# A change to a kernel

A Trainium2 kernel in Tile for eight cores. Each change is traced through the code before it is run; then its result is given, and at the end why.

## The inputs

From the reference program:

~~~python
D_MODEL = 1024
BATCH = 1
SEQ = 512
DEPTH = 1
MIX_WIDTH = D_MODEL
SSM_WIDTH = MIX_WIDTH // 2
ATTN_WIDTH = MIX_WIDTH - SSM_WIDTH
SSM_GROUP = 16
SSM_GROUPS = SSM_WIDTH // SSM_GROUP
SSM_STATE = 64
HEAD_DIM = 64
N_HEADS = ATTN_WIDTH // HEAD_DIM
IDX_HEADS = 8
IDX_DIM = 64
TOPK_MAX = 256
QBLOCK = 32
NUM_BUCKETS = 32
MAX_DISTANCE = 128
EPS = 1e-6
DT_MIN = 1e-3
DT_MAX = 1e-1
SPLITS = (SSM_WIDTH, SSM_WIDTH, ATTN_WIDTH, ATTN_WIDTH, ATTN_WIDTH, ATTN_WIDTH,
          IDX_HEADS * IDX_DIM, IDX_DIM, IDX_HEADS)
IN_WIDTH = 2 * SSM_WIDTH + 4 * ATTN_WIDTH + IDX_HEADS * IDX_DIM + IDX_DIM + IDX_HEADS
kernel_name = "hybrid_s5_dsa_parallel_heads"
~~~

The reference program's inputs, by name, type and shape, before any split over the cores:

~~~text
x: bfloat16 [1, 512, 1024]
c: bfloat16 [1, 1024]
rel_bias: bfloat16 [32, 8]
norm_g: bfloat16 [1, 1024]
w_ada: bfloat16 [1, 1024, 3072]
b_ada: bfloat16 [1, 3072]
w_in: bfloat16 [1, 1024, 3656]
q_gain: bfloat16 [1, 64]
k_gain: bfloat16 [1, 64]
a_re: bfloat16 [1, 32, 64]
a_im: bfloat16 [1, 32, 64]
log_dt: bfloat16 [1, 32]
b_re: bfloat16 [1, 32, 64, 16]
b_im: bfloat16 [1, 32, 64, 16]
c_re: bfloat16 [1, 32, 16, 64]
c_im: bfloat16 [1, 32, 16, 64]
d_skip: bfloat16 [1, 512]
w_glu: bfloat16 [1, 512, 512]
b_glu: bfloat16 [1, 512]
w_out: bfloat16 [1, 1024, 1024]
~~~

## The kernel

This version passes the check below. Parts that the changes do not touch are left out, as marked.

~~~python
import math
import ml_dtypes
import numpy as np
from concourse import bass, mybir
F32 = mybir.dt.float32
BF = mybir.dt.bfloat16
A = mybir.ActivationFunctionType
O = mybir.AluOpType
X = mybir.AxisListType.X
MESH = ("core_a", "core_b", "hbm")
GROUPS = [list(range(8))]
NEG = -1e30
MAGIC = 12582912.0
def input_shard_spec():
    return {
        "w_ada": (None, None, MESH),
        "b_ada": (None, MESH),
        "a_re": (None, MESH, None),
        "a_im": (None, MESH, None),
        "log_dt": (None, MESH),
        "b_re": (None, MESH, None, None),
        "b_im": (None, MESH, None, None),
# ... lines 23 to 48 left out
def kernel(tc, ins, outs):
# ... lines 50 to 60 left out
    with (
# ... lines 62 to 67 left out
        tc.tile_pool(name="dr", bufs=1, space=bass.MemoryType.DRAM) as dr,
        tc.manual_schedule(),
    ):
        def T(shape, dt, name):
            return sb.tile(shape, dt, name=name)
        def P(shape, dt, name):
            return pp.tile(shape, dt, name=name, tag="p")
        wz = T([128, 512], BF, "wz")
        v.memset(wz[:], 0.0)
        zt = pz.tile([128, 512], F32, name="zt")
        warm = zt[0:64, 384:512]
        def keep_warm(n, cols=128):
            for _ in range(n):
                t.matmul(warm[:, 0:cols], wz[:, 0:64], wz[:, 0:cols], start=True, stop=True)
# ... lines 82 to 87 left out
        vall = T([128, 8, 256], BF, "vall")
# ... lines 89 to 97 left out
        OH = T([33, 1024], BF, "OH")
        idf = T([128, 128], F32, "idf")
# ... lines 100 to 107 left out
        wR = T([128, 8, 256], BF, "wR")
        wr = w_in.rearrange("(k p) n -> p k n", p=128)
        def wcol(base):
            return wr[:, :, bass.ds(pid * 64 + base, 64)]
        are = T([128, 2], BF, "are")
# ... lines 113 to 118 left out
        dsk = T([128, 2], BF, "dsk")
        rb = T([33, 8], BF, "rb")
        gn = T([128, 1], BF, "gn")
# ... lines 122 to 128 left out
        slots = list(cc.sems)
        def bcast(pairs, kind, waits):
            r = slots.pop(0)
            n = 0
            for o_, i_ in pairs:
                if kind == "ag":
                    n += cc.remote_dma_broadcast_einops(o_, i_, remote_sem=r, repeat="R p f -> S p R f")
                else:
                    n += cc.remote_dma_broadcast_einops(o_, i_, remote_sem=r, rearrange="R p S f -> S p R f")
            cc.wait_inc(r, n, acquire=waits)
        def sl(ap):
            return ap.rearrange("p (S f) -> p S f", S=8)
# ... lines 141 to 167 left out
        one1 = T([1, 1], F32, "one1")
# ... lines 169 to 176 left out
        CL = T([128, 2, 2, 8, 32], BF, "CL")
# ... lines 178 to 210 left out
        NA = 9 + 128
        cyc = T([128, 2, 2, NA], F32, "cyc")
        cyr = T([128, 2, 2, NA], F32, "cyr")
        xT = T([128, 8, 512], BF, "xT")
        pts = [pl.tile([128, 4, 256], BF, name="pt", tag=f"L{kk}") for kk in range(4)]
        def xpose(i):
            for k in range(8):
                t.transpose(pts[i // 2 * 2 + k // 4][:, k % 4, 128 * (i % 2) : 128 * (i % 2) + 128], xs[:, i, 128 * k : 128 * k + 128], idb)
# ... lines 219 to 261 left out
        for j in range(4):
            sp.dma_start(out=dsk[32 * j : 32 * j + 32, :], in_=dkr)
        sp.dma_start(out=bgl[:], in_=ins["b_glu"][0].rearrange("(q p) -> p q", p=128))
        v.tensor_tensor(li[:], aim[:], dtt[:], O.mult)
        v.tensor_scalar(fr[:], li[:], 1.0 / (2 * math.pi), None, O.mult)
        v.tensor_scalar(ft[:], fr[:], MAGIC, MAGIC, O.add, O.subtract)
        v.tensor_tensor(fr[:], fr[:], ft[:], O.subtract)
        v.tensor_scalar(fr4[:], fr[:], 4.0, None, O.mult)
        v.tensor_scalar(ft4[:], fr4[:], MAGIC, MAGIC, O.add, O.subtract)
        v.tensor_tensor(fr4[:], fr4[:], ft4[:], O.subtract)
        def xt_evac(kk, half):
            c = slice(256 * half, 256 * half + 256)
            (s.copy if kk else v.tensor_copy)(xT[:, 4 * kk : 4 * kk + 4, c], pts[2 * half + kk][:])
        xpose(0)
        xoT = T([128, 8, 2, 64], BF, "xoT")
# ... lines 277 to 279 left out
        xpose(1)
        mv = T([128, 24], F32, "mv")
        s8 = T([128, 8], F32, "s8")
        shl = T([128, 8, 2], BF, "shl")
        msq = T([128, 8, 2], BF, "msq")
        v.tensor_copy(msq[:, :, 0], mall[:, :, 3])
        v.tensor_copy(mv[:].rearrange("p (r j) -> p r j", r=8), mall[:, :, 0:3])
        v.tensor_tensor(msq[:, :, 1], mall[:, :, 3], msq[:, :, 0], O.subtract)
        v.scalar_tensor_tensor(s8[:], mv[:, 8:16], 1.0, gb[:, 0:8], O.add, O.mult)
        v.tensor_copy(shl[:, :, 0], mv[:, 0:8])
        v.tensor_tensor(shl[:, :, 1], mv[:, 0:8], shl[:, :, 0], O.subtract)
        pms = P([128, 512], F32, "pms")
        for r in range(8):
            for hl in range(2):
                t.matmul(pms[:, 64 * r : 64 * r + 64], msq[:, r, hl : hl + 1].to_broadcast([128, 128]), id2b[:], start=hl == 0, stop=hl == 1)
        xt_evac(0, 0)
        v.tensor_tensor(lr[:], are[:], dtt[:], O.mult)
        for q in range(2):
            v.tensor_scalar(mag[:, q, :], jv, lr[:, q : q + 1], None, O.mult)
            v.tensor_scalar(cyc[:, q, 0, 0:9], jv, fr[:, q : q + 1], None, O.mult)
            v.tensor_scalar(cyc[:, q, 0, 9:NA], iom, fr4[:, q : q + 1], None, O.mult)
        xpose(2)
        keep_warm(10)
        lnm = T([128, 512], F32, "lnm")
        s.activation(lnm[:], pms[:], A.Ln, scale=1.0 / 1024, bias=epsc[:])
        ivr = T([2, 512], F32, "ivr")
        s.activation(ivr[:], lnm[0:2, :], A.Exp, scale=0.5)
        xt_evac(1, 0)
        ivh = T([2, 512], BF, "ivh")
        s.copy(ivh[:], ivr[:])
        rsb = T([128, 512], F32, "rsb")
        s.activation(rsb[:], lnm[:], A.Exp, scale=-0.5)
        ivl = T([2, 512], BF, "ivl")
        iv2 = T([1, 512], F32, "iv2")
        s.activation(mag[:], mag[:], A.Exp)
        tri = T([128, 2, 2, NA], F32, "tri")
        ftab = dr.tile([8, 1024], BF, name="ftab")
        fsb = T([8, 1024], BF, "fsb")
        bst = T([128, 4, 512], BF, "bst")
        def window(row, nrows):
            base = ftab[row : row + 1, bass.ds(448 - pid * 64, 512)]
            return bass.AP(base.tensor, base.offset, [[1, 64], [2048, nrows], [1, 512]], runtime_checks=base.runtime_checks,
                           dep_tracking_offset=ftab[row : row + 1, 0:512].offset)
        wAh = T([128, 8, 136], BF, "wAh")
        wAl = T([128, 8, 136], BF, "wAl")
        wBh = T([128, 8, 128], BF, "wBh")
        wBl = T([128, 8, 128], BF, "wBl")
        wRs = T([128, 8, 256], BF, "wRs")
        def lo_part(w, hi, lo, k):
            v.scalar_tensor_tensor(lo[:, k, :], w[:, k, :], s8[:, k : k + 1], hi[:, k, :], O.mult, O.subtract)
        def brow_mm(w, n):
            pb = P([2, n], F32, "pb")
            for k in range(8):
                t.matmul(pb[:], shl[:, k, :], w[:, k, :], start=k == 0, stop=k == 7)
            return pb
        def brow_split(pb, n, name):
            bh = T([2, n], BF, name + "h")
            bl = T([2, n], BF, name + "l")
            v.tensor_copy(bh[:], pb[:])
            v.tensor_tensor(bl[:], pb[:], bh[:], O.subtract)
            return bh, bl
        def proj(ps, hi, lo, k):
            t.matmul(ps, hi[:, k, 0:128], xT[:, k, :], start=k == 0, stop=False)
            t.matmul(ps, lo[:, k, 0:128], xT[:, k, :], start=False, stop=False)
        def hi_pool(w, hi, k):
            g.tensor_scalar(hi[:, k, :], w[:, k, :], s8[:, k : k + 1], 1.0, O.mult, O.mult)
        pbA = brow_mm(wA, 136)
        for k in range(8):
            hi_pool(wA, wAh, k)
        psA2 = [pl.tile([128, 512], F32, name="psA", tag=f"L{half}") for half in range(2)]
        psA = [p_[:, 0:256] for p_ in psA2]
        def projA(k, half):
            for w in (wAh, wAl):
                t.matmul(psA[half], w[:, k, 0:128], xT[:, k, 256 * half : 256 * half + 256], start=k == 0 and w is wAh, stop=False)
        pbB = None
        for k in range(8):
            lo_part(wA, wAh, wAl, k)
# ... lines 357 to 361 left out
        xt_evac(1, 1)
        s.preload_act_table_set("silu_and_others")
        v.tensor_scalar(cyc[:, :, 1, :], cyc[:, :, 0, :], 0.25, None, O.add)
        v.tensor_scalar(cyr[:], cyc[:], MAGIC, MAGIC, O.add, O.subtract)
        v.tensor_tensor(cyc[:], cyc[:], cyr[:], O.subtract)
        for k in range(4):
            hi_pool(wB, wBh, k)
        g.tensor_tensor(ivl[:], ivr[:], ivh[:], O.subtract)
        for k in range(4, 8):
            hi_pool(wB, wBh, k)
        s.activation(tri[:], cyc[:], A.Sin, scale=6.283185)
        for h in range(2):
            s.copy(xoT[:, 4 * h : 4 * h + 4, :, :],
                   pxo[:, :, 64 * h : 64 * h + 64].rearrange("p i (o q) -> p i o q", o=1).to_broadcast([128, 4, 2, 64]))
        bAh, bAl = brow_split(pbA, 136, "bA")
        pbB = brow_mm(wB, 128)
        for k in range(8):
            projA(k, 1)
        for half in range(2):
            c = slice(256 * half, 256 * half + 256)
            t.matmul(psA[half], bAh[:, 0:128], ivh[:, c], start=False, stop=False)
            t.matmul(psA[half], bAl[:, 0:128], ivh[:, c], start=False, stop=False)
            t.matmul(psA[half], bAh[:, 0:128], ivl[:, c], start=False, stop=True)
        qih = T([64, 512], BF, "qih")
        qil = T([64, 512], BF, "qil")
        kis = T([128, 512], BF, "kis")
        kih = T([128, 512], BF, "kih")
        lo_part(wB, wBh, wBl, 0)
        lo_part(wB, wBh, wBl, 1)
        lo_part(wB, wBh, wBl, 2)
        lo_part(wB, wBh, wBl, 3)
        ivo = T([2, 2, 2, 64], BF, "ivo")
        for d in range(2):
            v.tensor_copy(ivo[:, 0, d, :], ivh[:, bass.ds(pidv * 64, 64)])
            v.tensor_copy(ivo[:, 1, d, :], ivl[:, bass.ds(pidv * 64, 64)])
        for half in range(2):
            c = slice(256 * half, 256 * half + 256)
            s.copy(qih[:, c], psA[half][0:64, :])
            v.tensor_tensor(qil[:, c], psA[half][0:64, :], qih[:, c], O.subtract)
        bcast([(ist[0:64], sl(qih[:])), (ist[64:128], sl(qih[:])), (ilo[0:64], sl(qil[:])), (ilo[64:128], sl(qil[:]))], "a2a", [ist[:], ilo[:]])
        for half in range(2):
            c = slice(256 * half, 256 * half + 256)
            s.copy(kih[64:128, c], psA[half][64:128, :])
            v.tensor_tensor(kis[64:128, c], psA[half][64:128, :], kih[64:128, c], O.subtract)
        for half in range(2):
            c = slice(256 * half, 256 * half + 256)
            s.copy(kis[0:64, c], psA[half][64:128, :])
        for k in range(4, 8):
            lo_part(wB, wBh, wBl, k)
        v.tensor_copy(wg[64:128, 0, 0:2], kis[64:128, 0:2])
        s.preload_act_table_set("natural_log_exp_and_others")
        rsP = T([128, 128], F32, "rsP")
        rsH = T([128, 256], F32, "rsH")
        lam = T([128, 2, 2, 9], F32, "lam")
        for i in range(2):
            g.tensor_tensor(lam[:, :, i, :], mag[:], tri[:, :, i, 0:9], O.mult)
        for h in range(2):
            g.tensor_copy(rsH[64 * h : 64 * h + 64, :], rsb[64 * h : 64 * h + 64, 256 * h : 256 * h + 256])
        for k in range(8):
            hi_pool(wR, wRs, k)
        psB = pl.tile([128, 512], F32, name="psB", tag="L3")
        pwq = P([128, 8], F32, "pwq")
        ivo_h = ivo[:, 0].rearrange("p o q -> p (o q)")
        ivo_l = ivo[:, 1].rearrange("p o q -> p (o q)")
        wq = T([128, 4], F32, "wq")
        dw = T([128, 4, 64], F32, "dw")
        for k in range(8):
            for hl in (wAh, wAl):
                t.matmul(pwq[:], xoT[:, k].rearrange("p o q -> p (o q)"), hl[:, k, 128:136], start=k == 0 and hl is wAh, stop=False)
        t.matmul(pwq[:], ivo_h, bAh[:, 128:136], start=False, stop=False)
        t.matmul(pwq[:], ivo_h, bAl[:, 128:136], start=False, stop=False)
        t.matmul(pwq[:], ivo_l, bAh[:, 128:136], start=False, stop=True)
        for k in range(4):
            proj(psB[:], wBh, wBl, k)
        bBh, bBl = brow_split(pbB, 128, "bB")
        v.tensor_copy(wq[0:64, :], pwq[0:64, 0::2])
        v.tensor_copy(wq[64:128, :], pwq[64:128, 1::2])
        for hp in range(4):
            v.tensor_scalar(dw[:, hp, :], id2[:], wq[:, hp : hp + 1], None, O.mult)
        lmn = T([128, 2, 9], F32, "lmn")
        nr = T([128, 2], F32, "nr")
        kre = T([128, 2], F32, "kre")
        kim = T([128, 2], F32, "kim")
        v.tensor_tensor(tm[:], are[:], are[:], O.mult)
        v.tensor_tensor(tm2[:], aim[:], aim[:], O.mult)
        v.tensor_tensor(den[:], tm[:], tm2[:], O.add)
        v.reciprocal(den[:], den[:])
        v.tensor_scalar(lmn[:], lam[:, :, 1, :], -1.0, None, O.mult)
        v.tensor_scalar(nr[:], lam[:, :, 1, 1], 1.0, None, O.subtract)
        v.tensor_tensor(tm[:], lam[:, :, 0, 1], aim[:], O.mult)
        v.tensor_tensor(kim[:], lam[:, :, 0, 1], are[:], O.mult)
        v.tensor_tensor(kre[:], nr[:], are[:], O.mult)
        v.tensor_tensor(tm2[:], nr[:], aim[:], O.mult)
        v.tensor_tensor(kre[:], kre[:], tm[:], O.add)
        v.tensor_tensor(kim[:], kim[:], tm2[:], O.subtract)
        v.tensor_tensor(kre[:], kre[:], den[:], O.mult)
        v.tensor_tensor(kim[:], kim[:], den[:], O.mult)
        def b3(ap, n):
            return ap.rearrange("p (q o) -> p q o", o=1).to_broadcast([128, 2, n])
        Bre = T([128, 2, 16], F32, "Bre")
        Bim = T([128, 2, 16], F32, "Bim")
# ... lines 463 to 467 left out
        g.tensor_tensor(t17[:], bre[:], b3(kim[:], 16), O.mult)
        g.tensor_tensor(Bre[:], Bre[:], t16[:], O.subtract)
        g.tensor_tensor(Bim[:], Bim[:], t17[:], O.add)
        def cb5(ap, n):
            return ap.rearrange("p (o c) -> p o c", o=1).to_broadcast([128, n, 16])
        def lb(src, lo_, n):
            return src[:, lo_ : lo_ + n].rearrange("p (j o) -> p j o", o=1).to_broadcast([128, n, 16])
        def powers(e, q, dst, j0, nj, blk0, x_re, x_im):
            for part in range(2):
                ta = sb.tile([128, 5, 16], F32, name="ta", tag=f"ta{e is g}", bufs=2)
                tb = sb.tile([128, 5, 16], F32, name="tb", tag=f"tb{e is g}", bufs=2)
                a1, a2 = (x_re, x_im) if part == 0 else (x_im, x_re)
                neg = part == 1 and dst is CL
                e.tensor_tensor(ta[:, 0:nj, :], lb(lmn[:, q] if neg else lam[:, q, 1], j0, nj), cb5(a1, nj), O.mult)
                e.tensor_tensor(tb[:, 0:nj, :], lb(lam[:, q, 0], j0, nj), cb5(a2, nj), O.mult)
                op = O.add if (part == 1 and dst is Gd) else O.subtract
                for h2 in range(2):
                    r_ = slice(64 * h2, 64 * h2 + 64)
# ... lines 486 to 490 left out
        for h in range(2):
            t.matmul(psS[64 * h : 64 * h + 64, :], J2[0:64, 0:64], cst[:, 256 * h : 256 * h + 256], start=True, stop=False)
        rls = []
        def diag(hp, last=False):
            for h in range(2):
                t.matmul(psS[64 * h : 64 * h + 64, :], dw[:, hp, :], rls[hp][:, 256 * h : 256 * h + 256], start=False, stop=last)
        for hp in range(4):
            pr = pl.tile([128, 512], F32, name="pr", tag=f"L{(2, 0, 1, 2)[hp]}")
            for lo in range(2):
                for h2 in range(2):
                    h = 2 * hp + h2
                    o_ = pr[64 * h2 : 64 * h2 + 64, :]
                    if lo == 0:
                        t.matmul(o_, ist[:, h, :], kis[:], start=True, stop=False)
                    else:
                        t.matmul(o_, ilo[:, h, :], kis[:], start=False, stop=True)
            rl = sb.tile([128, 512], F32, name="rl", tag="rl", bufs=4)
            rls.append(rl)
            if hp % 2 == 0:
                s.activation(rl[:], pr[:], A.Relu)
            else:
                v.tensor_scalar(rl[:], pr[:], 0.0, None, O.max)
            if hp >= 1:
                diag(hp - 1)
            if hp < 3:
                proj(psB[:], wBh, wBl, 4 + hp)
        diag(3, True)
        proj(psB[:], wBh, wBl, 7)
        t.matmul(psB[:], bBh[:], ivh[:], start=False, stop=False)
        t.matmul(psB[:], bBl[:], ivh[:], start=False, stop=False)
        t.matmul(psB[:], bBh[:], ivl[:], start=False, stop=True)
        sqB = T([128, 512], F32, "sqB")
        s.activation(sqB[:], psB[:], A.Square)
        s.activation(iv2[:], ivr[0:1, :], A.Square)
        pct = P([128, 2, 32], BF, "pct")
        t.transpose(pct[:, 0, :], crl[:], idb[0:32, 0:32])
        t.transpose(pct[:, 1, :], cil[:], idb[0:32, 0:32])
        Ct = T([128, 2, 2, 16], F32, "Ct")
        pbR = brow_mm(wR, 256)
        bRh = T([2, 256], BF, "bRh")
        sco = T([128, 256], F32, "sco")
        scw = T([128, 256], F32, "scw")
        v.tensor_tensor(sco[:], psS, rsH[:], O.mult)
        hlB = T([128, 2, 512], BF, "hlB")
        inv = T([128, 512], F32, "inv")
        qn = T([128, 512], F32, "qn")
        gsc = T([128, 1], F32, "gsc")
        vloc = T([128, 4, 64], BF, "vloc")
        WT = T([128, 2, 2, 128], BF, "WT")
        t1C = T([128, 512], F32, "t1C")
        thC = T([128, 512], F32, "thC")
        siC = T([128, 512], BF, "siC")
        Xs = T([128, 2, 2, 128], F32, "Xs")
        G_ = T([128, 2, 2, 128], F32, "G_")
        xc = T([128, 2, 2, 128], F32, "xc")
        xsn = T([128, 2, 2, 128], F32, "xsn")
        Xp = T([128, 2, 2, 128], F32, "Xp")
        yc = T([128, 2, 2, 128], F32, "yc")
        ysn = T([128, 2, 2, 128], F32, "ysn")
        Tm = T([128, 2, 128], BF, "Tm")
        dskf = T([128, 2], F32, "dskf")
        gbc = T([128, 512], F32, "gbc")
        ps = {}
        pLs = []
        fills = {}
        gaps = []
        def trig(q, i):
            return tri[:, q, i, 9:NA].rearrange("p (o m) -> p o m", o=1).to_broadcast([128, 2, 128])
        def at(r):
            def deco(f):
                fills.setdefault(r, []).append(f)
                return f
            return deco
        ps["q"] = P([128, 512], F32, "pq")
        t.matmul(ps["q"][:], c64[:], iv2[:], start=True, stop=False)
        t.matmul(ps["q"][:], blk1[:], sqB[:], start=False, stop=True)
        s.copy(bRh[:], pbR[:])
        s.copy(Ct[:].rearrange("p r q c -> p r (q c)"), pct[:])
        for j in range(4):
            s.copy(rsP[32 * j : 32 * j + 32, :], rsb[32 * j : 32 * j + 32, j::4])
        s.activation(inv[:], ps["q"][:], A.Ln, scale=1.0 / 64)
        s.activation(inv[:], inv[:], A.Exp, scale=-0.5)
        s.preload_act_table_set("gelu_apprx_tanh_and_others")
        rsc = T([128, 4], F32, "rsc")
        prc = P([128, 4], F32, "prc")
        for i in range(4):
            t.matmul(prc[:, i : i + 1], rsb[0:1, 128 * i : 128 * i + 128], one1[:], start=True, stop=True)
        s.copy(rsc[:], prc[:])
        for n in range(2):
            pf = P([8, 512], F32, "pf")
            t.matmul(pf[:], rb[:], OH[:, 512 * n : 512 * n + 512], start=True, stop=True)
            s.copy(fsb[:, 512 * n : 512 * n + 512], pf[:])
        sp.dma_start(out=wg[:], in_=ins["w_glu"][0].rearrange("(q p) n -> p q n", p=128))
        wor = ins["w_out"][0].rearrange("(k p) n -> p k n", p=128)
        sp.dma_start(out=wo[:, 0:2, :], in_=wor[:, 0:2, :])
        sp.dma_start(out=ftab[0:8, :], in_=fsb[:])
        sp.dma_start(out=wo[:, 2:4, :], in_=wor[:, 2:4, :])
        for h2 in range(2):
            sp.dma_start(out=bst[64 * h2 : 64 * h2 + 64, :, :], in_=window(h2, 4))
        for i in range(2, 4):
            sp.dma_start(out=wo[:, 2 * i : 2 * i + 2, :], in_=wor[:, 2 * i : 2 * i + 2, :])
        U = T([128, 2, 128], BF, "U")
        psU = P([128, 2, 128], F32, "psU")
        for q in range(2):
            c0 = 192 + 32 * q
            for k in range(9):
                for j in range(4):
                    o_ = psU[32 * j : 32 * j + 32, q, :]
                    if k < 8:
                        t.matmul(o_, wRs[:, k, c0 : c0 + 32], xT[:, k, j::4], start=k == 0, stop=False, tile_position=(0, 32 * j))
                    else:
                        t.matmul(o_, bRh[:, c0 : c0 + 32], ivh[:, j::4], start=False, stop=True, tile_position=(0, 32 * j))
        v.tensor_scalar(gsc[0:64, :], gn[0:64, :], 0.125, None, O.mult)
        v.tensor_copy(gsc[64:128, :], gn[64:128, :])
        psV = P([128, 4, 64], F32, "psV")
        for i in range(4):
            for k in range(8):
                t.matmul(psV[:, i, :], xT[:, k, 128 * i : 128 * i + 128], wRs[:, k, 0:64], start=k == 0, stop=False)
            t.matmul(psV[:, i, :], ivh[:, 128 * i : 128 * i + 128], bRh[:, 0:64], start=False, stop=True)
        for i in range(4):
            s.activation(vloc[:, i, :], psV[:, i, :], A.Copy, scale=rsc[:, i : i + 1])
        pwt = P([128, 2, 2, 128], BF, "pwt")
        for q in range(2):
            for r in range(2):
                t.transpose(pwt[:, q, r, :], Gd[:, q, r].rearrange("p j c -> p (j c)"), idb)
        s.copy(WT[:], pwt[:])
        def piece(e):
            def deco(f):
                gaps.append((e, f))
                return f
            return deco
        def chunks(e, n, w, f, after=None):
            for i in range(n):
                @piece(e)
                def _(i=i):
                    f(slice(w * i, w * i + w))
                    if i == n - 1 and after:
                        after()
        for q in range(2):
            for part in range(2):
                ca = T([128, 5, 16], F32, f"ca{q}{part}")
                cb_ = T([128, 5, 16], F32, f"cb{q}{part}")
                @piece(4)
                def _(q=q, part=part, ca=ca, cb_=cb_):
                    a1, a2 = (Ct[:, 0, q, :], Ct[:, 1, q, :]) if part == 0 else (Ct[:, 1, q, :], Ct[:, 0, q, :])
                    v.tensor_tensor(ca[:], lb(lmn[:, q] if part else lam[:, q, 1], 0, 5), cb5(a1, 5), O.mult)
                    v.tensor_tensor(cb_[:], lb(lam[:, q, 0], 0, 5), cb5(a2, 5), O.mult)
                @piece(4)
                def _(q=q, part=part, ca=ca, cb_=cb_):
                    for h2 in range(2):
                        r_ = slice(64 * h2, 64 * h2 + 64)
                        v.tensor_tensor(CL[r_, q, part, 3:8, 16 * h2 : 16 * h2 + 16], ca[r_], cb_[r_], O.subtract)
        def after_u():
            ps["X"] = P([128, 2, 2, 128], F32, "pX")
            for q in range(2):
                for r in range(2):
                    t.matmul(ps["X"][:, q, r, :], WT[:, q, r, :], U[:, q, :], start=True, stop=True)
            s.copy(Xs[:], ps["X"][:])
            psC = P([128, 512], F32, "psC")
            ps["C"] = psC
            for k in range(8):
                t.matmul(psC[:], wRs[:, k, 64:192], xT[:, k, :], start=k == 0, stop=False)
            t.matmul(psC[:], bRh[:, 64:192], ivh[:], start=False, stop=True)
            ps["gt"] = P([128, 512], F32, "pgt")
            for k in range(8):
                h, i = k // 4, k % 4
                t.matmul(ps["gt"][64 * h : 64 * h + 64, 128 * i : 128 * i + 128], mv[:, 16 + k : 17 + k].to_broadcast([128, 64]), idf[:], start=True, stop=True)
            pT = P([128, 2, 128], F32, "pT")
            ps["T"] = pT
            for q in range(2):
                for r in range(2):
                    for j in range(4):
                        t.matmul(pT[32 * j : 32 * j + 32, q, :], Gd[:, q, r, 3, :],
                                 CL[:, q, r, 3 - j : 7 - j, :].rearrange("p j c -> p (j c)"),
                                 start=r == 0, stop=r == 1, tile_position=(0, 32 * j))
        @piece(8)
        def _():
            v.tensor_tensor(U[:], psU[:], rsP[:].rearrange("p (o m) -> p o m", o=1).to_broadcast([128, 2, 128]), O.mult)
            after_u()
        def after_qn():
            s.copy(hlB[:, 0, :], qn[:])
            g.tensor_tensor(hlB[:, 1, :], qn[:], hlB[:, 0, :], O.subtract)
            bcast([(qst[0:64], sl(hlB[0:64, 0, :])), (qst[64:128], sl(hlB[0:64, 0, :])), (qlo[:], sl(hlB[0:64, 1, :]))],
                  "a2a", [qst[:], qlo[:]])
            bcast([(kst[0:64], hlB[64:128, 0, :]), (kst[64:128], hlB[64:128, 1, :])], "ag", [kst[:]])
            bcast([(vall[:], vloc[:].rearrange("p i d -> p (i d)"))], "ag", [vall[:]])
            for q in range(2):
                g.tensor_tensor(xc[:, q], Xs[:, q], trig(q, 1), O.mult)
                g.tensor_tensor(xsn[:, q], Xs[:, q], trig(q, 0), O.mult)
                g.tensor_tensor(Xp[:, q, 0], xc[:, q, 0], xsn[:, q, 1], O.add)
                g.tensor_tensor(Xp[:, q, 1], xc[:, q, 1], xsn[:, q, 0], O.subtract)
        chunks(9, 4, 128, lambda c: v.scalar_tensor_tensor(qn[:, c], psB[:, c], gsc[:], inv[:, c], O.mult, O.mult), after_qn)
        for q in range(2):
            @piece(13)
            def _(q=q):
                if q == 0:
                    v.tensor_copy(dskf[:], dsk[:])
                v.scalar_tensor_tensor(Tm[:, q, :], idf[:], dskf[:, q : q + 1], ps["T"][:, q, :], O.mult, O.add)
        def after_t1():
            s.activation(thC[:], t1C[:], A.Tanh, scale=0.5)
            s.copy(gbc[:], ps["gt"][:])
        chunks(15, 4, 128, lambda c: v.tensor_tensor(t1C[:, c], ps["C"][:, c], rsb[:, c], O.mult), after_t1)
        def scan(e, q, r):
            @piece(e)
            def _():
                v.tensor_tensor_scan(G_[:, q, r, :], mag[:, q, 4:5].to_broadcast([128, 128]), Xp[:, q, r, :], 0.0, O.mult, O.add)
                if r == 1:
                    g.tensor_tensor(yc[:, q], G_[:, q], trig(q, 1), O.mult)
                    g.tensor_tensor(ysn[:, q], G_[:, q], trig(q, 0), O.mult)
                    g.tensor_tensor(Sp[:, q, 0, 1:128], yc[:, q, 0, 0:127], ysn[:, q, 1, 0:127], O.subtract)
                    g.tensor_tensor(Sp[:, q, 1, 1:128], yc[:, q, 1, 0:127], ysn[:, q, 0, 0:127], O.add)
        for r in range(2):
            scan(20, 0, r)
        def after_si():
            bcast([(szb[0:64, 1:9], sl(siC[0:64, :])), (szb[64:128, 0:8], sl(siC[0:64, :])),
                   (sab[0:64, 1:9], sl(siC[64:128, :])), (sab[64:128, 0:8], sl(siC[64:128, :]))],
                  "a2a", [szb[:], sab[:]])
        chunks(21, 4, 128, lambda c: v.scalar_tensor_tensor(siC[:, c], thC[:, c], 1.0, t1C[:, c], O.add, O.mult), after_si)
        for r in range(2):
            scan(26, 1, r)
        @at(10)
        def _():
            for hp in range(4):
                pL = pl.tile([128, 512], F32, name="pL", tag=f"L{hp}")
                pLs.append(pL)
                for lo in range(2):
                    for h2 in range(2):
                        h = 2 * hp + h2
                        o_ = pL[64 * h2 : 64 * h2 + 64, :]
                        if lo == 0:
                            t.matmul(o_, qst[:, h, :], kst[:, h, :], start=True, stop=False)
                        else:
                            t.matmul(o_, qlo[:, h, :], kst[0:64, h, :], start=False, stop=False)
                t.matmul(pL[:], J2, bst[:, hp, :], start=False, stop=False)
        yT = T([128, 8, 64], BF, "yT")
# ... lines 726 to 732 left out
        def ssm_out():
            pY = P([64, 512], F32, "pY")
            pYv = pY[:].rearrange("c (m j) -> c j m", j=4)
            for j in range(4):
                for r in range(3):
                    for q in range(2):
                        o_ = pYv[32 * q : 32 * q + 32, j, :]
                        if r == 0:
                            t.matmul(o_, Tm[:, q, 32 * j : 32 * j + 32], U[:, q, :], start=True, stop=False, tile_position=(0, 32 * q))
                        else:
                            t.matmul(o_, CL[:, q, r - 1, 4 + j, :], Sp[:, q, r - 1, :], start=False, stop=r == 2, tile_position=(0, 32 * q))
            s.activation(zT[:], pY[:], A.Gelu_apprx_tanh)
            bcast([(zb[0:64, 1:9], sl(zT[:])), (zb[64:128, 0:8], sl(zT[:]))], "a2a", [zb[:]])
            g.tensor_scalar(bgh[:], bgl[:], 0.5, 1.0, O.mult, O.mult)
            s.preload_act_table_set("exp_and_others")
        srt = T([128, 128], F32, "srt")
        e2f = T([64, 2, 64], F32, "e2f")
        v.tensor_copy(e2f[:], idf[0:64, 0:64].rearrange("p (o q) -> p o q", o=1).to_broadcast([64, 2, 64]))
        cur = sco
        def gap(n, every=False):
            while gaps and gaps[0][0] <= n or gaps and every:
                e = gaps.pop(0)
                e[1]()
                if not every and not (gaps and gaps[0][0] == e[0] == 4 and len(gaps) % 2):
                    break
        for r in range(16):
            m8 = srt[:, 8 * r : 8 * r + 8]
            v.max(out=m8, in_=cur[:])
            gap(2 * r)
            if r < 15:
                v.match_replace(scw[:], m8, cur[:], -3e38)
                cur = scw
                gap(2 * r + 1)
            for f in fills.get(r, ()):
                f()
            if r == 14:
                ssm_out()
            if 12 <= r < 15:
                t.matmul(warm[:, 0:8], onf[:, 0:64], m8, start=True, stop=True)
                keep_warm(10)
        gap(0, True)
        psh = P([64, 128], F32, "psh")
        t.matmul(psh[:], idf[64:128, 64:128], srt[64:128, :], start=True, stop=True)
        keep_warm(6)
        mrg = T([64, 129], F32, "mrg")
# ... lines 778 to 782 left out
        pth = P([128, 1], F32, "pth")
        t.matmul(pth[:], e2f[:].rearrange("p o q -> p (o q)"), thr[:], start=True, stop=True)
        keep_warm(6)
        thr2 = T([128, 1], F32, "thr2")
# ... lines 787 to 789 left out
        for hp in range(4):
# ... lines 791 to 796 left out
        PT = T([128, 4, 4, 128], BF, "PT")
        pya = zt[:, 0:256].rearrange("p (a b) -> p a b", a=4)
        def att_max(hp):
            v.tensor_reduce(nm[:, hp : hp + 1], pLs[hp][:], X, O.max, negate=True)
            s.activation(pe[:, hp, :], pLs[hp][:], A.Exp, bias=nm[:, hp : hp + 1], accum_out=sm[:, hp : hp + 1])
        def att_t(hp):
            v.reciprocal(rd[:, hp : hp + 1], sm[:, hp : hp + 1])
            v.tensor_scalar(pe[:, hp, :], pe[:, hp, :], rd[:, hp : hp + 1], None, O.mult)
            pPT = P([128, 4, 128], BF, "pPT")
            for kt in range(4):
                t.transpose(pPT[:, kt, :], pe[:, hp, 128 * kt : 128 * kt + 128], idb)
            keep_warm(4)
            if hp % 2 == 0:
                s.copy(PT[:, hp], pPT[:])
            else:
                v.tensor_copy(PT[:, hp], pPT[:])
        def att_v(hp):
            for kt in range(4):
                for h2 in range(2):
                    h = 2 * hp + h2
                    t.matmul(pya[64 * h2 : 64 * h2 + 64, hp, :], vall[:, h, 64 * kt : 64 * kt + 64],
                             PT[:, hp, kt, 64 * h2 : 64 * h2 + 64], start=kt == 0, stop=kt == 3)
        att_max(0)
# ... lines 820 to 834 left out
        for c in range(4):
            s.activation(thG[:, c, :], pG[:, c, :], A.Tanh, scale=0.5, bias=bgh[:, c : c + 1])
        v.scalar_tensor_tensor(zg[:], thG[:], 1.0, zv, O.add, O.mult)
        v.scalar_tensor_tensor(yT[:, 0:4, :], zg[:], 0.25, szv, O.mult, O.mult)
        v.scalar_tensor_tensor(yT[:, 4:8, :], pya[:], 0.5, sav, O.mult, O.mult)
# ... lines 840 to 842 left out
        for n in range(2):
            po = pl.tile([128, 256], F32, name="po", tag=f"L{n}")
            for k in range(8):
                for h in range(2):
                    c0 = 512 * h + 256 * n
                    t.matmul(po[64 * h : 64 * h + 64, :], yT[:, k, :], wo[:, k, c0 : c0 + 256], start=k == 0, stop=k == 7)
            v.tensor_tensor(of[:, 256 * n : 256 * n + 256], po[:], gbc[:, 256 * n : 256 * n + 256], O.mult)
            v.tensor_tensor(ob[:, n, :], of[:, 256 * n : 256 * n + 256], xo[:, 256 * n : 256 * n + 256], O.add)
            bcast([(oall[:, n], ob[:, n, :])], "ag", [oall[:, n]])
            for h in range(2):
                (sp if h == 0 else s).dma_start(out=orr[h, n], in_=oall[64 * h : 64 * h + 64, n])
        cc_cm.__exit__(None, None, None)
~~~

## The check

Each version is built for the chip and then run in the instruction-level simulator with its race detector on. The run must end, and the outputs must be finite and agree with the reference within bounds. A version can fail by a data race, a semaphore race, a deadlock, NaN or inf, wrong values, a read of memory that it has not written, or a refusal by the build. The simulator fills memory that was never written with NaN and refuses most reads of bytes that still belong to an earlier tile. Tile gives a tile its slot at its first write; tiles of one tag take their slots in the order in which the code first writes them, while other ready work may be reordered; a deadlock over slots is found when the kernel is built.

## Change 1, to the kernel above

~~~diff
--- before.py
+++ after.py
@@ -431,8 +431,10 @@
         t.matmul(pwq[:], ivo_h, bAh[:, 128:136], start=False, stop=False)
         t.matmul(pwq[:], ivo_h, bAl[:, 128:136], start=False, stop=False)
         t.matmul(pwq[:], ivo_l, bAh[:, 128:136], start=False, stop=True)
-        for k in range(4):
-            proj(psB[:], wBh, wBl, k)
+        pbR = brow_mm(wR, 256)
+        proj(psB[:], wBh, wBl, 0)
+        bRh = T([2, 256], BF, "bRh")
+        s.copy(bRh[:], pbR[:])
         bBh, bBl = brow_split(pbB, 128, "bB")
         v.tensor_copy(wq[0:64, :], pwq[0:64, 0::2])
         v.tensor_copy(wq[64:128, :], pwq[64:128, 1::2])
@@ -513,9 +515,10 @@
             if hp >= 1:
                 diag(hp - 1)
             if hp < 3:
-                proj(psB[:], wBh, wBl, 4 + hp)
+                proj(psB[:], wBh, wBl, 1 + hp)
         diag(3, True)
-        proj(psB[:], wBh, wBl, 7)
+        for k in range(4, 8):
+            proj(psB[:], wBh, wBl, k)
         t.matmul(psB[:], bBh[:], ivh[:], start=False, stop=False)
         t.matmul(psB[:], bBl[:], ivh[:], start=False, stop=False)
         t.matmul(psB[:], bBh[:], ivl[:], start=False, stop=True)
@@ -526,8 +529,6 @@
         t.transpose(pct[:, 0, :], crl[:], idb[0:32, 0:32])
         t.transpose(pct[:, 1, :], cil[:], idb[0:32, 0:32])
         Ct = T([128, 2, 2, 16], F32, "Ct")
-        pbR = brow_mm(wR, 256)
-        bRh = T([2, 256], BF, "bRh")
         sco = T([128, 256], F32, "sco")
         scw = T([128, 256], F32, "scw")
         v.tensor_tensor(sco[:], psS, rsH[:], O.mult)
@@ -564,18 +565,25 @@
         ps["q"] = P([128, 512], F32, "pq")
         t.matmul(ps["q"][:], c64[:], iv2[:], start=True, stop=False)
         t.matmul(ps["q"][:], blk1[:], sqB[:], start=False, stop=True)
-        s.copy(bRh[:], pbR[:])
         s.copy(Ct[:].rearrange("p r q c -> p r (q c)"), pct[:])
         for j in range(4):
             s.copy(rsP[32 * j : 32 * j + 32, :], rsb[32 * j : 32 * j + 32, j::4])
         s.activation(inv[:], ps["q"][:], A.Ln, scale=1.0 / 64)
         s.activation(inv[:], inv[:], A.Exp, scale=-0.5)
-        s.preload_act_table_set("gelu_apprx_tanh_and_others")
         rsc = T([128, 4], F32, "rsc")
-        prc = P([128, 4], F32, "prc")
-        for i in range(4):
-            t.matmul(prc[:, i : i + 1], rsb[0:1, 128 * i : 128 * i + 128], one1[:], start=True, stop=True)
-        s.copy(rsc[:], prc[:])
+        U = T([128, 2, 128], BF, "U")
+        psU = pl.tile([128, 2, 128], F32, name="psU", tag="L0")
+        for q in range(2):
+            c0 = 192 + 32 * q
+            for k in range(9):
+                for j in range(4):
+                    o_ = psU[32 * j : 32 * j + 32, q, :]
+                    if k < 8:
+                        t.matmul(o_, wRs[:, k, c0 : c0 + 32], xT[:, k, j::4], start=k == 0, stop=False, tile_position=(0, 32 * j))
+                    else:
+                        t.matmul(o_, bRh[:, c0 : c0 + 32], ivh[:, j::4], start=False, stop=True, tile_position=(0, 32 * j))
+        v.tensor_scalar(gsc[0:64, :], gn[0:64, :], 0.125, None, O.mult)
+        v.tensor_copy(gsc[64:128, :], gn[64:128, :])
         for n in range(2):
             pf = P([8, 512], F32, "pf")
             t.matmul(pf[:], rb[:], OH[:, 512 * n : 512 * n + 512], start=True, stop=True)
@@ -589,26 +597,6 @@
             sp.dma_start(out=bst[64 * h2 : 64 * h2 + 64, :, :], in_=window(h2, 4))
         for i in range(2, 4):
             sp.dma_start(out=wo[:, 2 * i : 2 * i + 2, :], in_=wor[:, 2 * i : 2 * i + 2, :])
-        U = T([128, 2, 128], BF, "U")
-        psU = P([128, 2, 128], F32, "psU")
-        for q in range(2):
-            c0 = 192 + 32 * q
-            for k in range(9):
-                for j in range(4):
-                    o_ = psU[32 * j : 32 * j + 32, q, :]
-                    if k < 8:
-                        t.matmul(o_, wRs[:, k, c0 : c0 + 32], xT[:, k, j::4], start=k == 0, stop=False, tile_position=(0, 32 * j))
-                    else:
-                        t.matmul(o_, bRh[:, c0 : c0 + 32], ivh[:, j::4], start=False, stop=True, tile_position=(0, 32 * j))
-        v.tensor_scalar(gsc[0:64, :], gn[0:64, :], 0.125, None, O.mult)
-        v.tensor_copy(gsc[64:128, :], gn[64:128, :])
-        psV = P([128, 4, 64], F32, "psV")
-        for i in range(4):
-            for k in range(8):
-                t.matmul(psV[:, i, :], xT[:, k, 128 * i : 128 * i + 128], wRs[:, k, 0:64], start=k == 0, stop=False)
-            t.matmul(psV[:, i, :], ivh[:, 128 * i : 128 * i + 128], bRh[:, 0:64], start=False, stop=True)
-        for i in range(4):
-            s.activation(vloc[:, i, :], psV[:, i, :], A.Copy, scale=rsc[:, i : i + 1])
         pwt = P([128, 2, 2, 128], BF, "pwt")
         for q in range(2):
             for r in range(2):
@@ -630,12 +618,12 @@
             for part in range(2):
                 ca = T([128, 5, 16], F32, f"ca{q}{part}")
                 cb_ = T([128, 5, 16], F32, f"cb{q}{part}")
-                @piece(4)
+                @piece(5)
                 def _(q=q, part=part, ca=ca, cb_=cb_):
                     a1, a2 = (Ct[:, 0, q, :], Ct[:, 1, q, :]) if part == 0 else (Ct[:, 1, q, :], Ct[:, 0, q, :])
                     v.tensor_tensor(ca[:], lb(lmn[:, q] if part else lam[:, q, 1], 0, 5), cb5(a1, 5), O.mult)
                     v.tensor_tensor(cb_[:], lb(lam[:, q, 0], 0, 5), cb5(a2, 5), O.mult)
-                @piece(4)
+                @piece(5)
                 def _(q=q, part=part, ca=ca, cb_=cb_):
                     for h2 in range(2):
                         r_ = slice(64 * h2, 64 * h2 + 64)
@@ -646,15 +634,11 @@
                 for r in range(2):
                     t.matmul(ps["X"][:, q, r, :], WT[:, q, r, :], U[:, q, :], start=True, stop=True)
             s.copy(Xs[:], ps["X"][:])
-            psC = P([128, 512], F32, "psC")
-            ps["C"] = psC
-            for k in range(8):
-                t.matmul(psC[:], wRs[:, k, 64:192], xT[:, k, :], start=k == 0, stop=False)
-            t.matmul(psC[:], bRh[:, 64:192], ivh[:], start=False, stop=True)
-            ps["gt"] = P([128, 512], F32, "pgt")
-            for k in range(8):
-                h, i = k // 4, k % 4
-                t.matmul(ps["gt"][64 * h : 64 * h + 64, 128 * i : 128 * i + 128], mv[:, 16 + k : 17 + k].to_broadcast([128, 64]), idf[:], start=True, stop=True)
+            for q in range(2):
+                g.tensor_tensor(xc[:, q], Xs[:, q], trig(q, 1), O.mult)
+                g.tensor_tensor(xsn[:, q], Xs[:, q], trig(q, 0), O.mult)
+                g.tensor_tensor(Xp[:, q, 0], xc[:, q, 0], xsn[:, q, 1], O.add)
+                g.tensor_tensor(Xp[:, q, 1], xc[:, q, 1], xsn[:, q, 0], O.subtract)
             pT = P([128, 2, 128], F32, "pT")
             ps["T"] = pT
             for q in range(2):
@@ -663,33 +647,43 @@
                         t.matmul(pT[32 * j : 32 * j + 32, q, :], Gd[:, q, r, 3, :],
                                  CL[:, q, r, 3 - j : 7 - j, :].rearrange("p j c -> p (j c)"),
                                  start=r == 0, stop=r == 1, tile_position=(0, 32 * j))
-        @piece(8)
-        def _():
-            v.tensor_tensor(U[:], psU[:], rsP[:].rearrange("p (o m) -> p o m", o=1).to_broadcast([128, 2, 128]), O.mult)
-            after_u()
+            psC = pl.tile([128, 512], F32, name="psC", tag="L2")
+            ps["C"] = psC
+            for k in range(8):
+                t.matmul(psC[:], wRs[:, k, 64:192], xT[:, k, :], start=k == 0, stop=False)
+            t.matmul(psC[:], bRh[:, 64:192], ivh[:], start=False, stop=True)
+            s.preload_act_table_set("gelu_apprx_tanh_and_others")
+            prc = P([128, 4], F32, "prc")
+            for i in range(4):
+                t.matmul(prc[:, i : i + 1], rsb[0:1, 128 * i : 128 * i + 128], one1[:], start=True, stop=True)
+            s.copy(rsc[:], prc[:])
+            psV = pl.tile([128, 4, 64], F32, name="psV", tag="L1")
+            for i in range(4):
+                for k in range(8):
+                    t.matmul(psV[:, i, :], xT[:, k, 128 * i : 128 * i + 128], wRs[:, k, 0:64], start=k == 0, stop=False)
+                t.matmul(psV[:, i, :], ivh[:, 128 * i : 128 * i + 128], bRh[:, 0:64], start=False, stop=True)
+            for i in range(4):
+                s.activation(vloc[:, i, :], psV[:, i, :], A.Copy, scale=rsc[:, i : i + 1])
+            ps["gt"] = P([128, 512], F32, "pgt")
+            for k in range(8):
+                h, i = k // 4, k % 4
+                t.matmul(ps["gt"][64 * h : 64 * h + 64, 128 * i : 128 * i + 128], mv[:, 16 + k : 17 + k].to_broadcast([128, 64]), idf[:], start=True, stop=True)
         def after_qn():
             s.copy(hlB[:, 0, :], qn[:])
             g.tensor_tensor(hlB[:, 1, :], qn[:], hlB[:, 0, :], O.subtract)
             bcast([(qst[0:64], sl(hlB[0:64, 0, :])), (qst[64:128], sl(hlB[0:64, 0, :])), (qlo[:], sl(hlB[0:64, 1, :]))],
                   "a2a", [qst[:], qlo[:]])
             bcast([(kst[0:64], hlB[64:128, 0, :]), (kst[64:128], hlB[64:128, 1, :])], "ag", [kst[:]])
-            bcast([(vall[:], vloc[:].rearrange("p i d -> p (i d)"))], "ag", [vall[:]])
-            for q in range(2):
-                g.tensor_tensor(xc[:, q], Xs[:, q], trig(q, 1), O.mult)
-                g.tensor_tensor(xsn[:, q], Xs[:, q], trig(q, 0), O.mult)
-                g.tensor_tensor(Xp[:, q, 0], xc[:, q, 0], xsn[:, q, 1], O.add)
-                g.tensor_tensor(Xp[:, q, 1], xc[:, q, 1], xsn[:, q, 0], O.subtract)
         chunks(9, 4, 128, lambda c: v.scalar_tensor_tensor(qn[:, c], psB[:, c], gsc[:], inv[:, c], O.mult, O.mult), after_qn)
-        for q in range(2):
-            @piece(13)
-            def _(q=q):
-                if q == 0:
-                    v.tensor_copy(dskf[:], dsk[:])
-                v.scalar_tensor_tensor(Tm[:, q, :], idf[:], dskf[:, q : q + 1], ps["T"][:, q, :], O.mult, O.add)
+        @piece(13)
+        def _():
+            v.tensor_tensor(U[:], psU[:], rsP[:].rearrange("p (o m) -> p o m", o=1).to_broadcast([128, 2, 128]), O.mult)
+            after_u()
         def after_t1():
             s.activation(thC[:], t1C[:], A.Tanh, scale=0.5)
             s.copy(gbc[:], ps["gt"][:])
-        chunks(15, 4, 128, lambda c: v.tensor_tensor(t1C[:, c], ps["C"][:, c], rsb[:, c], O.mult), after_t1)
+            bcast([(vall[:], vloc[:].rearrange("p i d -> p (i d)"))], "ag", [vall[:]])
+        chunks(17, 4, 128, lambda c: v.tensor_tensor(t1C[:, c], ps["C"][:, c], rsb[:, c], O.mult), after_t1)
         def scan(e, q, r):
             @piece(e)
             def _():
@@ -699,13 +693,19 @@
                     g.tensor_tensor(ysn[:, q], G_[:, q], trig(q, 0), O.mult)
                     g.tensor_tensor(Sp[:, q, 0, 1:128], yc[:, q, 0, 0:127], ysn[:, q, 1, 0:127], O.subtract)
                     g.tensor_tensor(Sp[:, q, 1, 1:128], yc[:, q, 1, 0:127], ysn[:, q, 0, 0:127], O.add)
+        for q in range(2):
+            @piece(19)
+            def _(q=q):
+                if q == 0:
+                    v.tensor_copy(dskf[:], dsk[:])
+                v.scalar_tensor_tensor(Tm[:, q, :], idf[:], dskf[:, q : q + 1], ps["T"][:, q, :], O.mult, O.add)
         for r in range(2):
-            scan(20, 0, r)
+            scan(21, 0, r)
         def after_si():
             bcast([(szb[0:64, 1:9], sl(siC[0:64, :])), (szb[64:128, 0:8], sl(siC[0:64, :])),
                    (sab[0:64, 1:9], sl(siC[64:128, :])), (sab[64:128, 0:8], sl(siC[64:128, :]))],
                   "a2a", [szb[:], sab[:]])
-        chunks(21, 4, 128, lambda c: v.scalar_tensor_tensor(siC[:, c], thC[:, c], 1.0, t1C[:, c], O.add, O.mult), after_si)
+        chunks(23, 4, 128, lambda c: v.scalar_tensor_tensor(siC[:, c], thC[:, c], 1.0, t1C[:, c], O.add, O.mult), after_si)
         for r in range(2):
             scan(26, 1, r)
         @at(10)
@@ -750,11 +750,10 @@
         v.tensor_copy(e2f[:], idf[0:64, 0:64].rearrange("p (o q) -> p o q", o=1).to_broadcast([64, 2, 64]))
         cur = sco
         def gap(n, every=False):
-            while gaps and gaps[0][0] <= n or gaps and every:
-                e = gaps.pop(0)
-                e[1]()
-                if not every and not (gaps and gaps[0][0] == e[0] == 4 and len(gaps) % 2):
-                    break
+            done = 0
+            while gaps and (every or gaps[0][0] <= n and (done == 0 or done == 1 and (gaps[0][0] < n - 1 or gaps[0][0] == 5))):
+                gaps.pop(0)[1]()
+                done += 1
         for r in range(16):
             m8 = srt[:, 8 * r : 8 * r + 8]
             v.max(out=m8, in_=cur[:])
~~~

### Trace

1. The diff in order.
 - Hunk 1: `pbR = brow_mm(wR, 256)` (tag "p") and the copy into `bRh` move up behind `pwq`; only `proj(psB, ..., 0)` stays there.
 - Hunk 2: `psB` (L3) takes k = 1 + hp inside the hp loop, then k = 4 to 7.
 - Hunk 3: the old `pbR`/`bRh` lines go.
 - Hunk 4: the old copy, the table preload and `prc` go; `psU` comes earlier, on tag L0 instead of "p"; `gsc` comes with it.
 - Hunk 5: the old `psU` and `psV` blocks go.
 - Hunk 6: the `ca`/`cb_` pieces go from threshold 4 to 5.
 - Hunks 7 and 8: `after_u` gets the gpsimd rotation, `pT`, `psC` (L2), preload, `prc`, `psV` (L1), `pgt`; the U piece goes from 8 to 13 and behind qn; the vall broadcast goes to `after_t1`; t1C from 15 to 17.
 - Hunk 9: Tm to 19, first scans to 21, siC to 23.
 - Hunk 10: `gap` gets a new rule of at most two pieces per call.

2. Tag "p" around the moved `pbR`. How many slots are there? The pool line is left out. In the version before, `pct` and `pbR` are both still to be read when `pq` is written, so three slots are likely. At the new place, `pbA` has been read by `brow_split(pbA, 136, "bA")`. The live tiles are `pbB`, `pwq` and `pbR`: three. `s.copy(bRh[:], pbR[:])`, `brow_split(pbB...)` and the two `wq` copies then read all three before `pct` is written. No slot is wanted before its holder's last read.

3. Operands of the moved `pbR`. `shl[:, k, :]` is [128, 2], `wR[:, k, :]` is [128, 256], the output [2, 256] fp32 takes 1 KiB of a bank. `shl` was written long before. `wR` was already read by `hi_pool(wR, wRs, k)` a few lines above, so its load is an ordinary dependency. The copy from PSUM to SBUF is on ScalarE, which may read PSUM. `bRh` is written before the new `psU` reads it under that name.

4. `psB` order. k = 0 runs first with `start=k == 0`; hp = 0, 1, 2 give k = 1, 2, 3; `range(4, 8)` gives 4 to 7; then the three `bB` terms, with stop on the last. Every k occurs once and only the first has start. Could another start clear the bits of this open group? The Trainium skill (PSUM) says `first_mm` clears one 2 KiB bank in the quadrants written. `psB` holds L3 alone; `pr` uses L2, L0, L1, L2 and `pbR` a "p" bank. Its sum is kept. `wBh` and `wBl` for all k were written earlier by `hi_pool` and `lo_part`.

5. `psU` on L0. The chain on L0 is pts[0], psA, pr of hp = 1, psU, pL of hp = 0, po. `pr` of hp = 1 is last read by `v.tensor_scalar(rl[:], pr[:], 0.0, None, O.max)`, earlier in the code. [128, 2, 128] fp32 is 1 KiB. For fixed q the four j write four different quadrants; q = 1 starts once all nine k of q = 0 are done, so its bit clear harms no open sum and the data of q = 0 stays. Its inputs `wRs`, `xT`, `bRh`, `ivh` are all written. `gsc` and `inv` are allocated above these lines, and `gn` is only read earlier than before.

6. "p" from there on: `pct`, `pq`, two `pf`, `pwt`, all read by ScalarE in the lines after their writes. Then in `after_u`: `pX` (copied to `Xs`), `pT`, `prc` (copied to `rsc`), `pgt`. At most `pT`, `pgt` and one more are live. `pgt` is read in `after_t1`, `pT` in Tm. `pY` follows in `ssm_out`.

7. The gap calls by hand. The list in order is: eight at 5, four qn at 9, U at 13, four t1C at 17, two Tm at 19, two scans at 21, four siC at 23, two scans at 26; 27 in all. n = 2r after max, 2r + 1 after match_replace.
 - n = 5, 6, 7, 8: two each by the `== 5` clause; all eight run.
 - n = 9: one qn (9 < 8 is false). n = 10: one. n = 11: one, then 9 < 10 allows the fourth, and `after_qn` runs.
 - n = 12: none. n = 13: U and `after_u`. n = 14 to 16: none.
 - n = 17: one t1C; n = 18: one; n = 19: two, and `after_t1` runs.
 - n = 20: Tm 0. n = 21: Tm 1; the next has 21 < 20 false.
 - r = 10 has now made its calls 20 and 21, and the fill `@at(10)` runs.
 - n = 22, 23: the scans of q = 0. n = 24: one siC. n = 25: two. n = 26: the last, and `after_si`.
 - n = 27, 28: the scans of q = 1. n = 29: nothing left. `ssm_out` follows at r = 14. `gap(0, True)` finds an empty list.

8. Does the r = 10 fill block on its L slots? L0 needs `psU` read: U at n = 13. L1 needs `psV` read: the four `vloc` activations in `after_u`. L2 needs `psC` read: the last t1C chunk at n = 19. L3 needs `psB` read: qn at n = 11 and `sqB` earlier. All four readers are issued before the four `pL` tiles are written, so the in-order tensor queue waits only on work that does not sit behind it. With the old `gap` rule t1C at 17 would have run on until n = 20; either way it is before 21.

9. L2 and L1 before that. `psC` follows `pr` of hp = 3, read by its max; `psV` follows `pr` of hp = 2, read by its Relu. Both lie before `after_u`. `psV`'s `rsc` scale is written by `s.copy(rsc[:], prc[:])` just above it. `psV` groups finish one i at a time.

10. Reads that could come before their writes.
 - `pT` reads `CL[..., 0..6]`: the pieces write 3:8 by n = 8, and `pT` is at n = 13. `Ct` is copied before the loop.
 - Tm reads `pT` and `dskf`, written in the q = 0 piece.
 - The scans read `Xp`, now written by gpsimd in `after_u` at n = 13, with `Xs` from ScalarE just before; the first scan is at n = 22. Gpsimd reads only SBUF there.
 - siC reads `thC` and `t1C` from n = 17 to 19.
 - `ssm_out` reads `Sp` and `Tm`: the last `Sp` write is at n = 28, in the same turn r = 14, earlier in the code.

11. ScalarE tables. The `gelu_apprx_tanh` preload now runs at n = 13. Before it, after the last Exp, ScalarE only makes copies (`fsb`, `WT`, `hlB`, `Xs`). The Trainium skill (ScalarE: Activation LUTs) says the cheap functions, copy among them, are in every set. The Tanh in `after_t1` at n = 19 and the Gelu come after the preload.

12. Broadcasts. `slots.pop(0)` is taken in the order mall, ist, q, k at n = 11, vall at n = 19, si at n = 26, z, and then twice for oall. The order and number are unchanged, each has its own semaphore, and all cores run the same order. `vloc` is complete at n = 13, before its broadcast, and is not written again; `vall` is read only in `att_v`, after the loop. Where `cc.wait_inc` sits is not shown; even if it stalls an engine at n = 19, what it waits for is sent by code issued earlier on every core, so no cycle forms.

13. Weighing. No slot, order, start flag or name was found broken. The riskiest new accesses are `psC` and `psU` in the L banks that `pL` takes over; they are closed by `chunks(17, ...)` ending at n = 19 and the U piece at n = 13, both before the r = 10 fill. What remains open is the left-out pool line and any left-out fill. The forecast is that the version passes.

Verdict before the run: it passes the check (chance of passing: 86 in 100).

### Result

The version passed the check.

## Why change 1 passed

A near version read memory that it had not written, or went out of bounds:

~~~text
concourse.bass_interp.WorkerFailure: Worker process crashed during simulation: 1 (exit code 1), 2 (exit code 1), 3 (exit code 1), 4 (exit code 1), 5 (exit code 1), 6 (exit code 1)
Worker 1 raised RuntimeError: Attempt to read data for sbuf tensor Xs_747 (id: 142) accessed memory that's uninitialized
(The other workers' errors are in this exception's `raised`, and on stderr.)
~~~

From that version to this one:

~~~diff
--- before.py
+++ after.py
@@ -635,4 +635,9 @@
                     t.matmul(ps["X"][:, q, r, :], WT[:, q, r, :], U[:, q, :], start=True, stop=True)
             s.copy(Xs[:], ps["X"][:])
+            for q in range(2):
+                g.tensor_tensor(xc[:, q], Xs[:, q], trig(q, 1), O.mult)
+                g.tensor_tensor(xsn[:, q], Xs[:, q], trig(q, 0), O.mult)
+                g.tensor_tensor(Xp[:, q, 0], xc[:, q, 0], xsn[:, q, 1], O.add)
+                g.tensor_tensor(Xp[:, q, 1], xc[:, q, 1], xsn[:, q, 0], O.subtract)
             pT = P([128, 2, 128], F32, "pT")
             ps["T"] = pT
@@ -670,9 +675,4 @@
                   "a2a", [qst[:], qlo[:]])
             bcast([(kst[0:64], hlB[64:128, 0, :]), (kst[64:128], hlB[64:128, 1, :])], "ag", [kst[:]])
-            for q in range(2):
-                g.tensor_tensor(xc[:, q], Xs[:, q], trig(q, 1), O.mult)
-                g.tensor_tensor(xsn[:, q], Xs[:, q], trig(q, 0), O.mult)
-                g.tensor_tensor(Xp[:, q, 0], xc[:, q, 0], xsn[:, q, 1], O.add)
-                g.tensor_tensor(Xp[:, q, 1], xc[:, q, 1], xsn[:, q, 0], O.subtract)
         chunks(9, 4, 128, lambda c: v.scalar_tensor_tensor(qn[:, c], psB[:, c], gsc[:], inv[:, c], O.mult, O.mult), after_qn)
         @piece(13)
@@ -751,9 +751,8 @@
         cur = sco
         def gap(n, every=False):
-            while gaps and gaps[0][0] <= n or gaps and every:
-                e = gaps.pop(0)
-                e[1]()
-                if not every and not (gaps and gaps[0][0] == e[0] == 5 and len(gaps) % 2):
-                    break
+            done = 0
+            while gaps and (every or gaps[0][0] <= n and (done == 0 or done == 1 and (gaps[0][0] < n - 1 or gaps[0][0] == 5))):
+                gaps.pop(0)[1]()
+                done += 1
         for r in range(16):
             m8 = srt[:, 8 * r : 8 * r + 8]
~~~

The riskiest spot is the producer and consumer of `Xs` once U moved behind the qn pieces. `Xs` is written by `s.copy(Xs[:], ps["X"][:])` inside `after_u`, which the U piece at threshold 13 calls. The four qn pieces at 9 now stand ahead of it in `gaps`, and the last of them calls `after_qn`.

In the near version the gpsimd loop reading `Xs` still stood in `after_qn`. The list is popped from the front, so `after_qn` is always issued before `after_u`: `g.tensor_tensor(xc[:, q], Xs[:, q], trig(q, 1), O.mult)` came ahead of the only write. Tile tracks dependencies in issue order, so no edge to a later write made that read wait. The message says this: `Xs_747` "accessed memory that's uninitialized".

In the passing version the loop stands directly behind `s.copy(Xs[:], ...)`, so every read follows its write. The first scan, issued at n = 22, follows the `Xp` writes of n = 13.

The deciding rule comes from the code (front-first popping of `gaps`) and from the message. The new `gap` only changes how many pieces run per call, not their order; it could not have cured this read.

On a chip. No chip run of this version is shown, and a pass in the simulator leaves that open.

The trace in hindsight. The forecast was right. Step 10 decided it: the `Xp` writes sit in `after_u` "with `Xs` from ScalarE just before", and the first scan is at n = 22. It named that risk and its closing line, though step 13 ranked the L banks higher.

The count in step 7 is right. Step 8 has one false remark: "With the old `gap` rule t1C at 17 would have run on until n = 20; either way it is before 21". The old rule takes a second piece only at threshold 4, and these pieces stand at 5, so it would run one piece per call: n = 5 to 12 the eight, 13 to 16 the qn, 17 U, and 18 to 21 t1C. The fill at r = 10 runs after call 21, so the conclusion of step 8 stands.

Step 2's slot count rested on a left-out line; the run shows only that the slots sufficed. Step 12 is false where it says that the place of `cc.wait_inc` is not shown: `cc.wait_inc(r, n, acquire=waits)` is the last line of `bcast`. By default it executes nothing and holds no engine; this core's later reads and writes of the buffers in `acquire=` wait for the count, so its conclusion stands.

To carry over. When deferred pieces in a front-popped list are reordered, check that every buffer read by one piece's callback is written by code issued ahead of that read: by code before the list is popped, by a piece or a callback that stands earlier in the list, or earlier in the same callback.
